# A change to a kernel

A Trainium2 kernel in raw Bass. Each change is traced through the code before it is run; then its result is given, and at the end why.

## The inputs

From the reference program:

~~~python
D_MODEL = 1024
BATCH = 1
SEQ = 512
DEPTH = 1
N_HEADS = 8
HEAD_DIM = 64
ATTN_WIDTH = N_HEADS * HEAD_DIM
KV_LATENT = 128
IDX_HEADS = 4
IDX_DIM = 32
TOPK_MAX = 256
Q_BLOCK = 128
ATTN_SCALE = HEAD_DIM ** -0.5
IDX_W_SCALE = (IDX_HEADS ** -0.5) * (IDX_DIM ** -0.5)
POOL_WINDOWS = (2, 4, 8, 16)
POOL_GROUPS = 4
POOL_GROUP_DIM = 128
POOL_WIDTH = POOL_GROUPS * POOL_GROUP_DIM
N_EXPERTS = 32
TOP_K = 4
D_FF = D_MODEL // 2
MOE_BLOCK = 512
SWIGLU_LIMIT = 7.0
SWIGLU_ALPHA = 1.702
RMS_EPS = 1e-6
COL_WIDTHS = (ATTN_WIDTH, KV_LATENT, IDX_HEADS * IDX_DIM, IDX_DIM, IDX_HEADS, POOL_WIDTH, D_MODEL, D_MODEL)
IN_WIDTH = sum(COL_WIDTHS)
SPLIT_OFFSETS = tuple(int(v) for v in np.cumsum(COL_WIDTHS)[:-1])
kernel_name = 'hybrid_dsa_pool_moe_adaln'
_drawn_inputs = setup_inputs
def setup_inputs(seed: int = 0) -> dict:
    key = jax.random.key(seed)
    ks = jax.random.split(key, 24)
    f32 = jnp.float32
    nrm = lambda k, shp, s: jax.random.normal(k, shp, f32) * s
    D = D_MODEL
    return {
        'x': nrm(ks[0], (BATCH, SEQ, D), 1.0),
        'c': nrm(ks[1], (BATCH, D), 1.0),
        'norm1_g': 1.0 + nrm(ks[2], (DEPTH, D), 0.05),
        'norm2_g': 1.0 + nrm(ks[3], (DEPTH, D), 0.05),
        'w_ada': nrm(ks[4], (DEPTH, D, 6 * D), 0.5 * D ** -0.5),
        'b_ada': nrm(ks[5], (DEPTH, 6 * D), 0.02),
        'w_in': nrm(ks[6], (DEPTH, D, IN_WIDTH), D ** -0.5),
        'kv_norm_g': 1.0 + nrm(ks[7], (DEPTH, KV_LATENT), 0.05),
        'w_uk': nrm(ks[8], (DEPTH, KV_LATENT, N_HEADS, HEAD_DIM), HEAD_DIM ** -0.5),
        'w_uv': nrm(ks[9], (DEPTH, KV_LATENT, N_HEADS, HEAD_DIM), KV_LATENT ** -0.5),
        'w_pool': nrm(ks[10], (DEPTH, POOL_GROUPS, POOL_GROUP_DIM, POOL_GROUP_DIM), POOL_GROUP_DIM ** -0.5),
        'pool_scale': 1.0 + nrm(ks[11], (DEPTH, POOL_WIDTH), 0.1),
        'w_a_up': nrm(ks[12], (DEPTH, ATTN_WIDTH, D), ATTN_WIDTH ** -0.5),
        'w_b_up': nrm(ks[13], (DEPTH, POOL_WIDTH, D), POOL_WIDTH ** -0.5),
        'w_out': nrm(ks[14], (DEPTH, D, D), D ** -0.5),
        'w_router': nrm(ks[15], (DEPTH, D, N_EXPERTS), D ** -0.5),
        'b_router': nrm(ks[16], (DEPTH, N_EXPERTS), 0.01),
        'w_gu': nrm(ks[17], (DEPTH, N_EXPERTS, D, 2 * D_FF), D ** -0.5),
        'b_gu': nrm(ks[18], (DEPTH, N_EXPERTS, 2 * D_FF), 0.02),
        'w_down': nrm(ks[19], (DEPTH, N_EXPERTS, D_FF, D), D_FF ** -0.5),
        'b_down': nrm(ks[20], (DEPTH, N_EXPERTS, D), 0.02),
        'final_g': 1.0 + nrm(ks[21], (D,), 0.05),
    }
def setup_inputs(seed=0):
    import zlib
    import numpy as np
    out = dict(_drawn_inputs(seed))
    spreads = {}
    factors = {'norm1_g': 2.991,
     'kv_norm_g': 4.879,
     'b_router': 11.006,
     'b_gu': 8.0,
     'b_down': 23.288,
     'norm2_g': 2.769}
    for name, (base, spread) in spreads.items():
        noise = np.random.default_rng([zlib.crc32(name.encode()), seed]).standard_normal(out[name].shape)
        drawn = base * np.exp(spread * noise) if base else spread * noise
        out[name] = __import__('jax').numpy.asarray(drawn.astype(out[name].dtype))
    for name, factor in factors.items():
        out[name] = (out[name] * factor).astype(out[name].dtype)
    return out
~~~

## The kernel

This version passes the check below. Parts that the changes do not touch are left out, as marked.

~~~python
from contextlib import ExitStack
import concourse.bass as bass
from concourse import mybir
from concourse.alu_op_type import AluOpType as ALU
F32 = mybir.dt.float32
BF16 = mybir.dt.bfloat16
F32R = mybir.dt.float32r
U32 = mybir.dt.uint32
ACT = mybir.ActivationFunctionType
AX = mybir.AxisListType
P = 128
T, D = 512, 1024
C = T // P
KD = D // P
H, HD = 8, 64
AW = H * HD
LAT = 128
IH, IDIM = 4, 32
PG = 4
WINDOWS = (2, 4, 8, 16)
PAD = 16
PW = PG * P
NE, TOPK, DFF = 32, 4, 512
KF = DFF // P
LIMIT, ALPHA, EPS = 7.0, 1.702, 1e-6
K_SEL = min(256, T // 4)
SCALE = HD ** -0.5
IDX_SCALE = (IH ** -0.5) * (IDIM ** -0.5)
COL_Q, COL_TOK = 0, AW
TOKW = LAT + IH * IDIM + IDIM + IH
COL_POOL = COL_TOK + TOKW
COL_GA = COL_POOL + PW
COL_GB = COL_GA + D
MASKED = -1e38
TAKEN = -3e38
HIDDEN = -1e30
NOWHERE = 4096.0
SLOTS = 96
HX = D + NE
CH = 512
GK = 2
GP = KD // GK
NG = 4
def trunk(nc, x, c, norm1_g, norm2_g, w_ada, b_ada, w_in, kv_norm_g, w_uk, w_uv, w_pool, pool_scale,
# ... lines 45 to 47 left out
    with ctx:
        def sb(name, shape, dt=F32):
            return ctx.enter_context(nc.sbuf_tensor(name, shape, dt))
        def sem(name):
            return ctx.enter_context(nc.semaphore(name))
        h2_dram = nc.dram_tensor("h2_rows", (T, HX), F32).ap()
        y_dram = nc.dram_tensor("moe_rows", (T, D), F32).ap()
        ada_dram = nc.dram_tensor("ada_rows", (4, D), F32).ap()
        ring = sb("ring", [P, 4, 4096])
        X = sb("X", [P, C, D])
        mix = sb("mix", [P, 4096])
        attn = sb("attn", [P, 5184])
        small = sb("small", [P, 2048])
        apad = sb("apad", [P, PG, PAD + T])
        T3 = sb("T3", [P, 3, T])
        ckv = sb("ckv", [P, C, LAT])
        wi = sb("wi", [P, C, IH])
        uvp = sb("uvp", [P, H, P])
        maskb = sb("maskb", [P, 1280])
        icnt = sb("icnt", [P, PG, PAD])
        ident = sb("ident", [P, P])
        ones = sb("ones", [P, P])
        iota = sb("iota", [P, P])
        tri = sb("tri", [P, P], BF16)
        onesb = sb("onesb", [P, P], BF16)
        tokid = sb("tokid", [P, C, 3], BF16)
# ... lines 74 to 81 left out
        wr = sb("wr", [P, KD, NE])
        br = sb("br", [NE, 1])
# ... lines 84 to 91 left out
        rankm = sb("rankm", [P, C, NE])
# ... lines 93 to 97 left out
        WC = sb("WC", [P, 2])
        iug = sb("iug", [P, 2], U32)
        ius = sb("ius", [P, 2], U32)
        ps = ctx.enter_context(nc.psum_tensor("ps", [P, 8, CH], F32))
        early = ExitStack()
        hT = early.enter_context(nc.sbuf_tensor("hT", [P, KD, T], F32))
        area_a = early.enter_context(nc.sbuf_tensor("area_a", [P, 4096], F32))
        area_b = early.enter_context(nc.sbuf_tensor("area_b", [P, 4096], F32))
        early.close()
        late = sb("late", [P, 4, T])
        xhl = sb("xhl", [P, 2, KD, slots], F32R)
        whl = sb("whl", [P, NG, 2, GK, CH], F32R)
        q_latT = area_a[:, :].rearrange("p (h t) -> p h t", h=H)
        xn = area_a[:, :].rearrange("p (c d) -> p c d", c=C)
# ... lines 112 to 114 left out
        h2 = area_a[:, :].rearrange("p (c d) -> p c d", c=C)
# ... lines 116 to 118 left out
        h2T = hT
# ... lines 120 to 125 left out
        g2b = attn[:, 3072:4096]
# ... lines 127 to 141 left out
        ss3, rstd3, ss4, rstd4 = (col[:, 32 + 4 * i:36 + 4 * i] for i in range(4))
        eps = col[:, 48:49]
        t8 = col[:, 49:57]
        lgT = attn[0:NE, 0:T]
        lr = attn[:, 640:640 + C * (NE + 8)].rearrange("p (c e) -> p c e", c=C)
        ex = attn[:, 512:512 + C * NE].rearrange("p (c e) -> p c e", c=C)
        OHN = 16
        oh = attn[:, 2048:3072].bitcast(BF16).rearrange("p (i s) -> p i s", i=OHN)
        b3 = small[0:3 * NE, 0:512].bitcast(BF16)
        braw = late[0:3 * NE, 0:2, :].rearrange("p a t -> p (a t)")
        bres = late[0:3 * NE, 2:4, :].rearrange("p a t -> p (a t)")
        XG = apad[:, :, :].rearrange("p g t -> p (g t)").rearrange("p (b d) -> p b d", b=2)
        xgT = mix[:, 0:KD * slots].rearrange("p (k s) -> p k s", k=KD)
        Y = mix[:, 1024:3072].rearrange("p (b d) -> p b d", b=2)
# ... lines 156 to 165 left out
        zero = area_b[:, 0:512]
        def ada_piece(j):
            return w_ada[0, :, j * CH:(j + 1) * CH].rearrange("(p k) n -> p k n", k=KD)
        def in_piece(at, width):
            return w_in[0, :, at:at + width].rearrange("(k p) n -> p k n", p=P)
        PIECES = ([("a", j, ada_piece(j)) for j in range(4)]
# ... lines 172 to 181 left out
        FR = 4
        NFP = len(PIECES)
        place = {(k, i): n for n, (k, i, _) in enumerate(PIECES)}
        LAST_JOB = {("tok", 0): ("tok", C - 1), ("q", 0): ("q", 3), ("pool", 0): ("pool", PG - 1),
# ... lines 186 to 188 left out
        def piece(kind, i=0):
            s = place[kind, i] % FR
            src = PIECES[place[kind, i]][2]
            k, n = src.shape[1], src.shape[2]
            return ring[:, s, 0:k * n].rearrange("p (k n) -> p k n", k=k)
        JOBS = ([("sv", 0, "D"), ("uk", 0, "A")]
# ... lines 195 to 214 left out
        for ch in range(C):
            JOBS += [("out", 2 * ch, "D"), ("out", 2 * ch + 1, "D")]
            if ch:
                JOBS += [("h2T", 2 * ch - 2, "A"), ("h2T", 2 * ch - 1, "A")]
        JOBS += [("h2T", 6, "A"), ("h2T", 7, "A"), ("rout", 0, "A"), ("rt", 0, "D"), ("rank", 0, "D"),
                 ("ix", 0, "D"), ("ix", 1, "D")]
        number = {(k, i): n for n, (k, i, _) in enumerate(JOBS)}
        emptied = [sum(1 for j in JOBS[:n + 1] if j[2] == JOBS[n][2]) for n in range(len(JOBS))]
        NJ = len(JOBS)
        def bank(kind, i=0):
            return ps[:, number[kind, i] % 8, :]
        piece_in = [sem(f"piece_in{i}") for i in range(4)]
        acc_ok = sem("acc_ok")
        job_done = sem("job_done")
        by_act, by_vec = sem("by_act"), sem("by_vec")
        c_in, x_in, sv_in, kvg_in = sem("c_in"), sem("x_in"), sem("sv_in"), sem("kvg_in")
        uk_in, uv_in, pool_in, wr_in, bg_in = (sem("uk_in"), sem("uv_in"), sem("pool_in"),
                                               sem("wr_in"), sem("bg_in"))
        brow_in, row_out, rows_in, g2_in = sem("brow_in"), sem("row_out"), sem("rows_in"), sem("g2_in")
        h2_out, wt_out, zero_out = sem("h2_out"), sem("wt_out"), sem("zero_out")
# ... lines 235 to 243 left out
        ss3_ok, h2_ok = sem("ss3_ok"), sem("h2_ok")
# ... lines 245 to 249 left out
        b3_ok = sem("b3_ok")
# ... lines 251 to 255 left out
        hi_ok, lo_ok = sem("hi_ok"), sem("lo_ok")
        granule_used = sem("granule_used")
# ... lines 258 to 266 left out
        OVER = (T - 1) // slots
# ... lines 268 to 270 left out
        def rows(dram):
            return dram.rearrange("(c p) d -> p c d", p=P)
        def spread(row, n=D):
            return row.rearrange("(o n) -> o n", o=1).broadcast_to([P, n])
        def expert_pieces(e):
            gu = w_gu[0, bass.ds(e, 1), :, :].rearrange("a (k p) n -> p (a k) n", p=P)
            dn = w_down[0, bass.ds(e, 1), :, :].rearrange("a (k p) n -> p (a k) n", p=P)
            return gu[:, :, 0:DFF], gu[:, :, DFF:2 * DFF], dn
        SG, SU, SD = (NFP - 4) % FR, (NFP - 3) % FR, ((NFP - 2) % FR, (NFP - 1) % FR)
        gate_w, up_w = (ring[:, s, :].rearrange("p (k n) -> p k n", k=KD) for s in (SG, SU))
        down_w = [ring[:, s, :].rearrange("p (k n) -> p k n", k=KF) for s in SD]
        front_of = [sum(1 for n in range(NFP) if n % FR == s) for s in range(FR)]
        def came(eng, slot, n):
            eng.wait_ge(piece_in[slot], n * 16 + 16 * (front_of[slot] + 1))
        def turned(b):
            return ps[:, b, :].rearrange("p (k s) -> p k s", k=4)[:, :, 0:slots]
        block = ctx.enter_context(nc.Block())
        @block.sync
        def _(sp):
# ... lines 290 to 294 left out
            def used(n):
                kind, i, _ = PIECES[n]
                if kind == "a":
                    sp.wait_ge(acc_ok, i + 1)
                else:
                    sp.wait_ge(job_done, number[LAST_JOB[kind, i]] + 1)
# ... lines 301 to 313 left out
            def load_gate(e):
                sp.wait_ge(lo_ok, e * 2 * GP - GP)
                sp.dma_start(gate_w, expert_pieces(e)[0]).then_inc(piece_in[SG], 16)
            def load_rest(e, b, first=False, last=False):
                sp.wait_ge(lo_ok, e * 2 * GP)
                sp.dma_start(up_w, expert_pieces(e)[1]).then_inc(piece_in[SU], 16)
                if not last:
                    load_gate(e + 1)
                if not first:
                    sp.wait_ge(dn_done, e - 1)
                sp.dma_start(down_w[b], expert_pieces(e)[2]).then_inc(piece_in[SD[b]], 16)
# ... lines 325 to 336 left out
                        sp.wait_ge(ov_go, r * NE + e + 1)
                        for d_, s_ in zip((gate_w, up_w, down_w[0]), expert_pieces(e)):
                            sp.dma_start(d_, s_).then_inc(ov_w, 16)
            sp.wait_ge(b3_ok, 1)
            sp.dma_start(bdn, b_down[0].rearrange("e (a n) -> e a n", a=2)).then_inc(bd_in, 16)
            sp.dma_start(fgb, spread(final_g)).then_inc(fg_in, 16)
            sp.wait_ge(moe_done, 1)
# ... lines 344 to 349 left out
        def _(pool):
            chain = [0]
            def link(ins):
                chain[0] += 1
                ins.then_inc(pool_chain, 1)
                pool.wait_ge(pool_chain, chain[0])
# ... lines 356 to 416 left out
            for half in range(2):
                pool.dma_start(ada_half[half],
                               b_ada[0, 2 * D:6 * D].rearrange("(r a n) -> r a n", r=4, a=2)[:, half, :]
                               ).then_inc(brow_in, 16)
            pool.wait_ge(by_vec, emptied[number["row", 11]])
            for half in range(2):
                pool.dma_start(ada_dram.rearrange("r (a n) -> r a n", a=2)[:, half, :],
                               ada_half[half]).then_inc(row_out, 16)
            pool.wait_ge(row_out, 32)
            pool.wait_ge(job_done, number["V", C - 1] + 1)
            pool.dma_start(g1b, spread(ada_dram[0])).then_inc(rows_in, 16)
            pool.dma_start(sh2b, spread(ada_dram[1])).then_inc(rows_in, 16)
            pool.dma_start(A2b, spread(ada_dram[2])).then_inc(rows_in, 16)
            pool.dma_start(n2b, spread(norm2_g[0])).then_inc(rows_in, 16)
            pool.wait_ge(job_done, number["B", KD - 1] + 1)
            link(nc.gpsimd.memset(zero, 0.0))
            yz = y_dram.rearrange("(p a) (b n) -> p (a b) n", a=T // P, n=CH)
            for j in range(8):
                pool.dma_start(yz[:, j, :], zero).then_inc(zero_out, 16)
            pool.wait_ge(job_done, number["A", KD - 1] + 1)
            link(nc.gpsimd.memset(XG[:, :, :], 0.0))
            for ch in range(C):
                pool.wait_ge(h2_ok, ch + 1)
                pool.dma_start(rows(h2_dram)[:, ch, 0:D], h2[:, ch, :]).then_inc(h2_out, 16)
            pool.wait_ge(ss3_ok, C)
            pool.dma_start(g2b, spread(ada_dram[3])).then_inc(g2_in, 16)
            pool.wait_ge(job_done, number["rout", 0] + 1)
            for part in range(3):
                pool.dma_start(braw[part * NE:(part + 1) * NE, :], b_gu[0]).then_inc(bg_in, 16)
            pool.wait_ge(bg_in, 48)
            link(nc.gpsimd.tensor_copy(b3, braw))
            link(nc.gpsimd.tensor_tensor(bres, braw, b3, ALU.subtract))
            nc.gpsimd.tensor_copy(b3[NE:2 * NE, :], bres[NE:2 * NE, :])
            link(nc.gpsimd.tensor_copy(b3[2 * NE:3 * NE, :], bres[2 * NE:3 * NE, :]))
            link(nc.gpsimd.tensor_tensor(braw[2 * NE:3 * NE, :], bres[2 * NE:3 * NE, :],
                                         b3[2 * NE:3 * NE, :], ALU.subtract))
            nc.gpsimd.tensor_copy(b3[2 * NE:3 * NE, :], braw[2 * NE:3 * NE, :]).then_inc(b3_ok, 1)
            pool.wait_ge(b3_ok, 1)
            pool.wait_ge(wt_ok, 1)
            pool.dma_start(rows(h2_dram)[:, :, D:HX], wth[:, :, :]).then_inc(wt_out, 16)
            last_row = pool.to_reg(T - 1)
            def gather(b, done):
                pool.indirect_dma_start(out=XG[0:slots, b, :], out_offset=None, in_=h2_dram,
                                        in_offset=bass.IndirectOffsetOnAxis(ap=iug[0:slots, b:b + 1], axis=0),
                                        bounds_check=last_row, oob_is_err=False).then_inc(done, 16)
            def scatter(b, which, done):
                pool.indirect_dma_start(out=y_dram, in_=Y[0:slots, b, :], in_offset=None,
                                        out_offset=bass.IndirectOffsetOnAxis(ap=which, axis=0),
                                        bounds_check=last_row, oob_is_err=False,
                                        compute_op=ALU.add).then_inc(done, 16)
# ... lines 467 to 473 left out
            def wait_apart(s_, value):
                pool.wait_ge(s_, value)
                pool.sem_inc(pool_steps, 1)
            def gather_ahead(e, b):
                wait_apart(wc_ok, e + 1)
                nc.gpsimd.tensor_copy(iug[:, b:b + 1], idx[:, bass.ds(e + 2, 1)]).then_inc(iug_ok, 1)
                wait_apart(iug_ok, e + 1)
                gather(b, xg_in[b])
            def add_rows(e, b, first=False):
                if not first:
                    wait_apart(y_added, e * 16)
                nc.gpsimd.tensor_copy(ius[:, b:b + 1], idx[:, bass.ds(e, 1)]).then_inc(ius_ok, 1)
                pool.wait_ge(ius_ok, e + 1)
                wait_apart(y_ok, e + 1)
                scatter(b, ius[0:slots, b:b + 1], y_added)
# ... lines 489 to 514 left out
        def _(act):
            chain = [0]
            def link(ins):
                chain[0] += 1
                ins.then_inc(act_chain, 1)
                act.wait_ge(act_chain, chain[0])
            def job(kind, i=0):
                act.wait_ge(job_done, number[kind, i] + 1)
                return bank(kind, i)
# ... lines 524 to 549 left out
            def index_chunk(ch):
                n = P * (ch + 1)
                for h in range(IH):
                    src = job("idx", 4 * ch + h)
                    if relus[0] >= 2:
                        act.wait_ge(relu_used, relus[0] - 1)
                    nc.scalar.activation(relu[:, relus[0] % 2, 0:n], src[:, 0:n], ACT.Relu).then_inc(by_act, 1)
                    relus[0] += 1
# ... lines 558 to 569 left out
            for g in range(8):
# ... lines 571 to 582 left out
                nc.scalar.activation(o_latT[:, 4 * hh:4 * hh + 4, :].rearrange("p h q -> p (h q)"),
                                     job("O", g), ACT.Copy).then_inc(by_act, 1)
                if hh:
                    nc.scalar.activation(oT[:, :, ch * P:(ch + 1) * P],
                                         job("V", ch).rearrange("p (a q) -> p a q", a=4),
                                         ACT.Copy).then_inc(by_act, 1)
            for m in range(KD):
                src = job("ga", m)
                if m >= 2:
                    act.wait_ge(by_vec, emptied[number["A", m - 2]])
                nc.scalar.activation(relu[:, m % 2, :], src, ACT.Tanh, scale=0.5).then_inc(by_act, 1)
            def h2T_copy(ch):
                for half in range(2):
                    nc.scalar.activation(h2T[:, 4 * half:4 * half + 4, ch * P:(ch + 1) * P],
                                         job("h2T", 2 * ch + half).rearrange("p (k t) -> p k t", k=4),
                                         ACT.Copy).then_inc(by_act, 1)
            for ch in range(C):
                act.wait_ge(by_vec, emptied[number["out", 2 * ch + 1]])
                link(nc.scalar.activation(sq, X[:, ch, :], ACT.Square, accum_out=ss3[:, ch:ch + 1]))
                nc.scalar.activation(ss3[:, ch:ch + 1], ss3[:, ch:ch + 1], ACT.Sqrt, scale=1.0 / D,
                                     bias=eps).then_inc(ss3_ok, 1)
                if ch:
                    h2T_copy(ch - 1)
            h2T_copy(C - 1)
            act.wait_ge(wr_in, 32)
            nc.scalar.activation(lgT, job("rout")[0:NE, :], ACT.Identity, bias=br[:, 0:1]).then_inc(by_act, 1)
            act.wait_ge(nm_ok, 1)
            for ch in range(C):
                nc.scalar.activation(ex[:, ch, :], lg[:, ch, 0:NE], ACT.Exp, bias=nm1[:, ch:ch + 1]).then_inc(ex_ok, 1)
            def xgT_copy(ok):
                nc.scalar.activation(xgT[:, 0:4, :], turned(4), ACT.Copy)
                nc.scalar.activation(xgT[:, 4:8, :], turned(5), ACT.Copy).then_inc(ok, 1)
            def rows_high(e):
                act.wait_ge(tx_done, e + 1)
                nc.scalar.activation(xhl[:, 0, 0:4, :], turned(4), ACT.Copy)
                nc.scalar.activation(xhl[:, 0, 4:8, :], turned(5), ACT.Copy).then_inc(xh_ok, 1)
            def weights_high(e, up, first=False):
                came(act, SU if up else SG, e)
                w = up_w if up else gate_w
                for j in range(GP):
                    if not first:
                        act.wait_ge(granule_used, e * 2 * GP + (up * GP + j - NG + 1))
                    nc.scalar.activation(whl[:, j % NG, 0, :, :], w[:, j * GK:(j + 1) * GK, :],
                                         ACT.Copy).then_inc(hi_ok, 1)
            def tanh_gate(e):
                act.wait_ge(gt_ok, e + 1)
                nc.scalar.activation(th, gt, ACT.Tanh, scale=0.5 * ALPHA).then_inc(th_ok, 1)
            def token_weights(e, b):
                nc.scalar.activation(WC[0:slots, b:b + 1], XG[0:slots, b, bass.ds(e + D, 1)], ACT.Copy).then_inc(wc_ok, 1)
            def weighted(e, b, reused=True):
                act.wait_ge(dn_done, e + 1)
                if reused:
                    act.wait_ge(y_added, e * 16 - 16)
                act.wait_ge(wt_ok, 1)
                nc.scalar.activation(Y[0:slots, b, 0:CH], ps[0:slots, 2, :], ACT.Copy, scale=WC[0:slots, b:b + 1])
                nc.scalar.activation(Y[0:slots, b, CH:D], ps[0:slots, 3, :], ACT.Copy,
                                     scale=WC[0:slots, b:b + 1]).then_inc(y_ok, 1)
            def actT_copy(e):
                act.wait_ge(ta_done, e + 1)
                nc.scalar.activation(actT[:, :, :], turned(6), ACT.Copy).then_inc(actT_ok, 1)
            def expert(e, b, reused=True, last=False):
                weights_high(e, 1)
                tanh_gate(e)
                if not last:
                    weights_high(e + 1, 0)
                    rows_high(e + 1)
                weighted(e - 1, 1 - b, reused)
                actT_copy(e)
                if not last:
                    act.wait_ge(y_ok, e)
                    token_weights(e + 1, 1 - b)
            act.wait_ge(h2_out, 16 * C)
            act.wait_ge(zero_out, 16 * 8)
            weights_high(0, 0, first=True)
            rows_high(0)
            token_weights(0, 0)
            weights_high(0, 1)
# ... lines 660 to 697 left out
        def _(dve):
            chain = [0]
            def link(ins):
                chain[0] += 1
                ins.then_inc(dve_chain, 1)
                dve.wait_ge(dve_chain, chain[0])
            def job(kind, i=0):
                dve.wait_ge(job_done, number[kind, i] + 1)
                return bank(kind, i)
# ... lines 707 to 786 left out
            def ada_rows(j):
                r, half = (j - 4) // 2, (j - 4) % 2
                row = small[32 * r:32 * r + 1, 1536 * half:1536 * half + CH]
                v.tensor_tensor(row, job("row", j)[32 * r:32 * r + 1, :], row, ALU.add).then_inc(by_vec, 1)
# ... lines 791 to 820 left out
            for m in range(KD):
                b_ = job("A", m)
                dve.wait_ge(by_act, emptied[number["ga", m]])
                t = relu[:, m % 2, :]
                link(v.scalar_tensor_tensor(out=t, in0=t, scalar=1.0, in1=b_, op0=ALU.add, op1=ALU.mult))
                v.tensor_tensor(mT[:, m, :], mT[:, m, :], t, ALU.add).then_inc(by_vec, 1)
            dve.wait_ge(rows_in, 64)
            link(v.scalar_tensor_tensor(out=A2b, in0=A2b, scalar=1.0, in1=n2b, op0=ALU.add, op1=ALU.mult))
            def h2_rows(ch):
                dve.wait_ge(ss3_ok, ch + 1)
                link(v.reciprocal(rstd3[:, ch:ch + 1], ss3[:, ch:ch + 1]))
                link(v.scalar_tensor_tensor(out=h2[:, ch, :], in0=X[:, ch, :], scalar=rstd3[:, ch:ch + 1],
                                            in1=A2b, op0=ALU.mult, op1=ALU.mult))
                v.tensor_tensor(h2[:, ch, :], h2[:, ch, :], sh2b, ALU.add).then_inc(h2_ok, 1)
            for ch in range(C):
                if ch:
                    h2_rows(ch - 1)
                for half in range(2):
# ... lines 839 to 843 left out
                    v.tensor_tensor(X[:, ch, sl], X[:, ch, sl], t, ALU.add).then_inc(by_vec, 1)
            dve.wait_ge(by_vec, emptied[number["out", 2 * C - 1]])
            h2_rows(C - 1)
            v.tensor_copy(lg[:, :, 0:NE], job("rt")[:, 0:C * NE].rearrange("p (c e) -> p c e", c=C)).then_inc(by_vec, 1)
            dve.wait_ge(by_vec, emptied[number["rt", 0]])
            for ch in range(C):
                last = v.max(out=m8[:, ch, :], in_=lg[:, ch, 0:NE])
            link(last)
            v.tensor_scalar(nm1[:, :], m8[:, :, 0], -1.0, None, ALU.mult).then_inc(nm_ok, 1)
            link(v.memset(m8[:, :, TOPK:8], MASKED))
            for ch in range(C):
# ... lines 855 to 874 left out
            def token_rows(b_, lo, n):
                b_ = b_.rearrange("p (e a) -> p e a", a=3)
                v.tensor_scalar(ixa[:, 0, lo:lo + n], b_[:, :, 2], -NOWHERE, NOWHERE, ALU.mult, ALU.add)
                link(v.tensor_scalar(ixa[:, 1, lo:lo + n], b_[:, :, 0], float(P), None, ALU.mult))
                link(v.tensor_tensor(ixa[:, 1, lo:lo + n], b_[:, :, 1], ixa[:, 1, lo:lo + n], ALU.add))
                return v.tensor_tensor(idx[:, lo:lo + n], ixa[:, 0, lo:lo + n], ixa[:, 1, lo:lo + n], ALU.add)
            for e in range(NE):
                for ch in range(C):
                    n = e * C + ch
                    if n >= OHN:
                        dve.wait_ge(oh_used, n // C - OHN // C + 1)
                    v.tensor_scalar(oh[:, n % OHN, :], iota[:, :], rankm[:, ch, e:e + 1], None,
                                    ALU.is_equal).then_inc(oh_ok, 1)
                if e == 3:
                    dve.wait_ge(oh_used, 2)
                    token_rows(bank("ix", 0)[:, 0:6], 0, 2).then_inc(idx_ok, 1)
            dve.wait_ge(oh_used, NE)
            token_rows(bank("ix", 1)[:, 0:3 * (NE - 2)], 2, NE - 2).then_inc(idx_ok, 1)
            def weights_low(e, up):
                w = up_w if up else gate_w
                for j in range(GP):
                    dve.wait_ge(hi_ok, e * 2 * GP + (up * GP + j + 1))
                    v.tensor_tensor(whl[:, j % NG, 1, :, :], w[:, j * GK:(j + 1) * GK, :], whl[:, j % NG, 0, :, :],
                                    ALU.subtract).then_inc(lo_ok, 1)
            def rows_low(e):
                dve.wait_ge(xh_ok, e + 1)
                for half in range(2):
                    ks = slice(4 * half, 4 * half + 4)
                    last = v.tensor_tensor(xhl[:, 1, ks, :], turned(4 + half), xhl[:, 0, ks, :], ALU.subtract)
                last.then_inc(xl_ok, 1)
            def expert(e, last=False):
                weights_low(e, 1)
                dve.wait_ge(granule_used, e * 2 * GP + GP)
                v.tensor_scalar(gt, ps[0:slots, 0, :], LIMIT, None, ALU.min).then_inc(gt_ok, 1)
                if not last:
                    weights_low(e + 1, 0)
                dve.wait_ge(granule_used, e * 2 * GP + 2 * GP)
                v.tensor_scalar(up1, ps[0:slots, 1, :], LIMIT, -LIMIT, ALU.min, ALU.max).then_inc(up_ok, 1)
                dve.wait_ge(up_ok, e + 1)
                v.scalar_tensor_tensor(out=up1, in0=up1, scalar=1.0, in1=gt, op0=ALU.add,
                                       op1=ALU.mult).then_inc(prod_ok, 1)
                if not last:
                    rows_low(e + 1)
                dve.wait_ge(prod_ok, e + 1)
                dve.wait_ge(th_ok, e + 1)
                v.scalar_tensor_tensor(out=av, in0=th, scalar=1.0, in1=up1, op0=ALU.add,
                                       op1=ALU.mult).then_inc(av_ok, 1)
            weights_low(0, 0)
            rows_low(0)
            with dve.Fori(0, NE - 1) as e:
                expert(e)
            expert(NE - 1, last=True)
            most = dve.value_load(cmaxi[0:1, 0:1], min_val=0, max_val=T)
            with dve.If(most > slots):
                with dve.Fori(0, OVER) as r:
                    v.tensor_scalar(rankm[:, :, :], rankm[:, :, :], -float(slots), None, ALU.add).then_inc(ov_rk, 1)
                    dve.wait_ge(ov_rk, r + 1)
                    dve.sem_inc(dve_steps, 1)
                    with dve.Fori(0, NE) as e:
                        n = r * NE + e
                        dve.wait_ge(ov_go, n + 1)
                        for ch in range(C):
                            last = v.tensor_scalar(oh[:, ch, :], iota[:, :], rankm[:, ch, bass.ds(e, 1)], None,
                                                   ALU.is_equal)
                        last.then_inc(ov_oh, 1)
                        dve.wait_ge(ov_ix, n + 1)
                        b_ = ps[:, 7, :]
                        v.tensor_scalar(ixa[:, 0, 0:1], b_[:, 2:3], -NOWHERE, NOWHERE, ALU.mult, ALU.add)
                        v.tensor_scalar(ixa[:, 1, 0:1], b_[:, 0:1], float(P), None, ALU.mult).then_inc(ov_i1, 1)
                        dve.wait_ge(ov_i1, n * 2 + 1)
                        v.tensor_tensor(ixa[:, 1, 0:1], b_[:, 1:2], ixa[:, 1, 0:1], ALU.add).then_inc(ov_i1, 1)
# ... lines 946 to 968 left out
            def result(ch):
                dve.wait_ge(ss4_ok, ch + 1)
                link(v.reciprocal(rstd4[:, ch:ch + 1], ss4[:, ch:ch + 1]))
                v.scalar_tensor_tensor(out=res[:, ch, :], in0=X[:, ch, :], scalar=rstd4[:, ch:ch + 1], in1=fgb,
                                       op0=ALU.mult, op1=ALU.mult).then_inc(res_ok, 1)
# ... lines 974 to 981 left out
        def _(pe):
            mm = nc.tensor.matmul
            def start(kind, i=0):
                n = number[kind, i]
                if n >= 8:
                    pe.wait_ge(by_act if JOBS[n - 8][2] == "A" else by_vec, emptied[n - 8])
                return bank(kind, i)
            def have(kind, i=0):
                n = place[kind, i]
                pe.wait_ge(piece_in[n % FR], 16 * (n // FR + 1))
                return piece(kind, i)
            def chain(out_, pairs, done=None, by=1, start_=True):
                for n, (a, b) in enumerate(pairs):
                    last = mm(out_, a, b, start=(n == 0 and start_), stop=(n == len(pairs) - 1))
                if done is not None:
                    last.then_inc(done, by)
                return last
            def emptied_by(kind, i=0):
                n = number[kind, i]
                pe.wait_ge(by_act if JOBS[n][2] == "A" else by_vec, emptied[n])
# ... lines 1002 to 1037 left out
            def index_chunk(ch):
                emptied_by("tr", C - 1)
                for h in range(IH):
                    b_ = start("idx", 4 * ch + h)
                    r = slice(IDIM * h, IDIM * (h + 1))
                    mm(b_[:, 0:P * (ch + 1)], qiT[r, ch * P:(ch + 1) * P], kiT[r, 0:P * (ch + 1)], start=True,
                       stop=True, tile_position=(IDIM * h, 0)).then_inc(job_done, 1)
            def by_feature(kind, i, w, m):
                b_ = start(kind, i)
                return chain(b_, [(w[:, k, m * P:(m + 1) * P], hT[:, k, :]) for k in range(KD)], job_done)
# ... lines 1048 to 1067 left out
            def ada_sum(j):
                b_ = start("row", j)
                pe.wait_ge(acc_ok, j + 1)
                mm(b_, ones[:, :], acc[j], start=True, stop=True).then_inc(job_done, 1)
# ... lines 1072 to 1112 left out
            def h2_turn(ch):
                pe.wait_ge(h2_ok, ch + 1)
                for half in range(2):
                    b_ = start("h2T", 2 * ch + half)
                    for k in range(4):
                        at = (4 * half + k) * P
                        last = nc.tensor.transpose(b_[:, k * P:(k + 1) * P], h2[:, ch, at:at + P], ident[:, :])
                    last.then_inc(job_done, 1)
            wo = [have("wo", half) for half in range(2)]
            for ch in range(C):
                for half in range(2):
                    b_ = start("out", 2 * ch + half)
# ... lines 1125 to 1127 left out
                    last.then_inc(job_done, 1)
                if ch:
                    h2_turn(ch - 1)
            h2_turn(C - 1)
            b_ = start("rout")
            emptied_by("h2T", 7)
            pe.wait_ge(wr_in, 32)
            chain(b_[0:NE, :], [(wr[:, k, :], h2T[:, k, :]) for k in range(KD)], job_done)
            b_ = start("rt")
            emptied_by("rout")
            for ch in range(C):
                last = nc.tensor.transpose(b_[:, ch * NE:(ch + 1) * NE], lgT[:, ch * P:(ch + 1) * P], ident[0:NE, 0:NE])
            last.then_inc(job_done, 1)
# ... lines 1141 to 1147 left out
            for part, lo, hi in ((0, 0, 2), (1, 2, NE)):
                b_ = start("ix", part)
                for e in range(lo, hi):
                    at = 3 * (e - lo)
                    for ch in range(C):
                        n = e * C + ch
                        pe.wait_ge(oh_ok, n + 1)
                        last = mm(b_[:, at:at + 3], oh[:, n % OHN, :], tokid[:, ch, :], start=(ch == 0), stop=(ch == C - 1))
                    last.then_inc(oh_used, 1)
            pe.wait_ge(idx_ok, 2)
            pe.wait_ge(b3_ok, 1)
            def turn_rows(b, done):
                for k in range(KD):
                    last = nc.tensor.transpose(ps[:, 4 + k // 4, (k % 4) * P:(k % 4) * P + slots],
                                               XG[0:slots, b, k * P:(k + 1) * P], ident[0:slots, 0:slots])
                last.then_inc(done, 1)
            def biases(e, half):
                pe.wait_ge(b3_ok, 1)
                mm(ps[0:slots, half, :], sel3[:, bass.ds(e, 1)].broadcast_to([3 * NE, slots]), b3[:, half * CH:(half + 1) * CH],
                   start=True, stop=False)
            def up_half(e, half, w, done):
                biases(e, half)
                for k in range(KD):
                    last = mm(ps[0:slots, half, :], xgT[:, k, :], w[:, k, :], start=False, stop=(k == KD - 1))
                last.then_inc(done, 1)
            def up_half_parts(e, half):
                biases(e, half)
                for j in range(GP):
                    pe.wait_ge(lo_ok, e * 2 * GP + (half * GP + j + 1))
                    for q in range(GK):
                        k = j * GK + q
                        for a, b in ((0, 0), (0, 1), (1, 0)):
                            last = mm(ps[0:slots, half, :], xhl[:, a, k, :], whl[:, j % NG, b, q, :], start=False,
                                      stop=(k == KD - 1 and a == 1))
                    last.then_inc(granule_used, 1)
            def turn_act(done):
                for k in range(KF):
                    last = nc.tensor.transpose(ps[:, 6, k * P:k * P + slots], av[:, k * P:(k + 1) * P],
                                               ident[0:slots, 0:slots])
                last.then_inc(done, 1)
            def down(w, done):
                for half in range(2):
                    for k in range(KF):
                        last = mm(ps[0:slots, 2 + half, :], actT[:, k, :], w[:, k, half * CH:(half + 1) * CH],
                                  start=(k == 0), stop=(k == KF - 1))
                last.then_inc(done, 1)
            def expert(e, b, half_e, first=False, last=False):
                pe.wait_ge(xl_ok, e + 1)
                for half in range(2):
                    up_half_parts(e, half)
                if not last:
                    pe.wait_ge(xg_in[1 - b], (half_e + b) * 16 + 16)
                    turn_rows(1 - b, tx_done)
                if not first:
                    pb = 1 - b
                    came(pe, SD[pb], half_e + b - 1)
                    pe.wait_ge(actT_ok, e)
                    if not isinstance(e, int) or e > 1:
                        pe.wait_ge(y_ok, e - 1)
                    down(down_w[pb], dn_done)
                pe.wait_ge(av_ok, e + 1)
                turn_act(ta_done)
# ... lines 1210 to 1223 left out
            with pe.If(most > slots):
                with pe.Fori(0, OVER) as r:
                    with pe.Fori(0, NE) as e:
                        n = r * NE + e
                        pe.wait_ge(ov_oh, n + 1)
                        for ch in range(C):
                            last = mm(ps[:, 7, 0:3], oh[:, ch, :], tokid[:, ch, :], start=(ch == 0), stop=(ch == C - 1))
                        last.then_inc(ov_ix, 1)
                        pe.wait_ge(ov_xg, n * 16 + 16)
                        turn_rows(0, ov_tx)
# ... lines 1234 to 1253 left out
_INS = ['x', 'c', 'norm1_g', 'norm2_g', 'w_ada', 'b_ada', 'w_in', 'kv_norm_g', 'w_uk', 'w_uv', 'w_pool',
        'pool_scale', 'w_a_up', 'w_b_up', 'w_out', 'w_router', 'b_router', 'w_gu', 'b_gu', 'w_down', 'b_down',
        'final_g']
def kernel(**inputs):
# ... lines 1258 to 1263 left out
    for name in _INS:
        a = _np.ascontiguousarray(inputs[name])
        arrays[f"in_{name}_dram"] = a
        args.append(nc.dram_tensor(f"in_{name}_dram", a.shape, _mybir.dt.from_np(a.dtype), kind="ExternalInput").ap())
    args.append(nc.dram_tensor("out_0_dram", (1, T, D), F32, kind="ExternalOutput").ap())
# ... lines 1269 to 1272 left out
~~~

## The check

Each version is built for the chip and then run in the instruction-level simulator with its race detector on. The run must end, and the outputs must be finite and agree with the reference within bounds. A version can fail by a data race, a semaphore race, a deadlock, NaN or inf, wrong values, a read of memory that it has not written, or a refusal by the build. The simulator fills memory that was never written with NaN and refuses most reads of bytes that still belong to an earlier tile.

## Change 1, to the kernel above

~~~diff
--- before.py
+++ after.py
@@ -67,7 +67,7 @@
         icnt = sb("icnt", [P, PG, PAD])
         ident = sb("ident", [P, P])
         ones = sb("ones", [P, P])
-        iota = sb("iota", [P, P])
+        iota = sb("iota", [P, P], BF16)
         tri = sb("tri", [P, P], BF16)
         onesb = sb("onesb", [P, P], BF16)
         tokid = sb("tokid", [P, C, 3], BF16)
@@ -101,11 +101,11 @@
         ps = ctx.enter_context(nc.psum_tensor("ps", [P, 8, CH], F32))
         early = ExitStack()
         hT = early.enter_context(nc.sbuf_tensor("hT", [P, KD, T], F32))
+        area_b = early.enter_context(nc.sbuf_tensor("area_b", [P, 4096], F32))
         area_a = early.enter_context(nc.sbuf_tensor("area_a", [P, 4096], F32))
-        area_b = early.enter_context(nc.sbuf_tensor("area_b", [P, 4096], F32))
         early.close()
         late = sb("late", [P, 4, T])
-        xhl = sb("xhl", [P, 2, KD, slots], F32R)
+        xhl = sb("xhl", [P, 2, KD, P], F32R)[:, :, :, 0:slots]
         whl = sb("whl", [P, NG, 2, GK, CH], F32R)
         q_latT = area_a[:, :].rearrange("p (h t) -> p h t", h=H)
         xn = area_a[:, :].rearrange("p (c d) -> p c d", c=C)
@@ -142,14 +142,14 @@
         ss3, rstd3, ss4, rstd4 = (col[:, 32 + 4 * i:36 + 4 * i] for i in range(4))
         eps = col[:, 48:49]
         t8 = col[:, 49:57]
-        lgT = attn[0:NE, 0:T]
+        lgT = T3[0:NE, 2, :]
         lr = attn[:, 640:640 + C * (NE + 8)].rearrange("p (c e) -> p c e", c=C)
         ex = attn[:, 512:512 + C * NE].rearrange("p (c e) -> p c e", c=C)
         OHN = 16
         oh = attn[:, 2048:3072].bitcast(BF16).rearrange("p (i s) -> p i s", i=OHN)
         b3 = small[0:3 * NE, 0:512].bitcast(BF16)
-        braw = late[0:3 * NE, 0:2, :].rearrange("p a t -> p (a t)")
-        bres = late[0:3 * NE, 2:4, :].rearrange("p a t -> p (a t)")
+        braw = T3[0:3 * NE, 0:2, :].rearrange("p a t -> p (a t)")
+        bres = uvp[0:3 * NE, :, :].rearrange("p a t -> p (a t)")
         XG = apad[:, :, :].rearrange("p g t -> p (g t)").rearrange("p (b d) -> p b d", b=2)
         xgT = mix[:, 0:KD * slots].rearrange("p (k s) -> p k s", k=KD)
         Y = mix[:, 1024:3072].rearrange("p (b d) -> p b d", b=2)
@@ -216,7 +216,9 @@
             JOBS += [("out", 2 * ch, "D"), ("out", 2 * ch + 1, "D")]
             if ch:
                 JOBS += [("h2T", 2 * ch - 2, "A"), ("h2T", 2 * ch - 1, "A")]
-        JOBS += [("h2T", 6, "A"), ("h2T", 7, "A"), ("rout", 0, "A"), ("rt", 0, "D"), ("rank", 0, "D"),
+            if ch > 1:
+                JOBS += [("rout", ch - 2, "A")]
+        JOBS += [("rout", 2, "A"), ("h2T", 6, "A"), ("h2T", 7, "A"), ("rout", 3, "A"), ("rt", 0, "D"), ("rank", 0, "D"),
                  ("ix", 0, "D"), ("ix", 1, "D")]
         number = {(k, i): n for n, (k, i, _) in enumerate(JOBS)}
         emptied = [sum(1 for j in JOBS[:n + 1] if j[2] == JOBS[n][2]) for n in range(len(JOBS))]
@@ -337,7 +339,7 @@
                         sp.wait_ge(ov_go, r * NE + e + 1)
                         for d_, s_ in zip((gate_w, up_w, down_w[0]), expert_pieces(e)):
                             sp.dma_start(d_, s_).then_inc(ov_w, 16)
-            sp.wait_ge(b3_ok, 1)
+            sp.wait_ge(job_done, number["rout", C - 1] + 1)
             sp.dma_start(bdn, b_down[0].rearrange("e (a n) -> e a n", a=2)).then_inc(bd_in, 16)
             sp.dma_start(fgb, spread(final_g)).then_inc(fg_in, 16)
             sp.wait_ge(moe_done, 1)
@@ -428,19 +430,6 @@
             pool.dma_start(sh2b, spread(ada_dram[1])).then_inc(rows_in, 16)
             pool.dma_start(A2b, spread(ada_dram[2])).then_inc(rows_in, 16)
             pool.dma_start(n2b, spread(norm2_g[0])).then_inc(rows_in, 16)
-            pool.wait_ge(job_done, number["B", KD - 1] + 1)
-            link(nc.gpsimd.memset(zero, 0.0))
-            yz = y_dram.rearrange("(p a) (b n) -> p (a b) n", a=T // P, n=CH)
-            for j in range(8):
-                pool.dma_start(yz[:, j, :], zero).then_inc(zero_out, 16)
-            pool.wait_ge(job_done, number["A", KD - 1] + 1)
-            link(nc.gpsimd.memset(XG[:, :, :], 0.0))
-            for ch in range(C):
-                pool.wait_ge(h2_ok, ch + 1)
-                pool.dma_start(rows(h2_dram)[:, ch, 0:D], h2[:, ch, :]).then_inc(h2_out, 16)
-            pool.wait_ge(ss3_ok, C)
-            pool.dma_start(g2b, spread(ada_dram[3])).then_inc(g2_in, 16)
-            pool.wait_ge(job_done, number["rout", 0] + 1)
             for part in range(3):
                 pool.dma_start(braw[part * NE:(part + 1) * NE, :], b_gu[0]).then_inc(bg_in, 16)
             pool.wait_ge(bg_in, 48)
@@ -452,6 +441,18 @@
                                          b3[2 * NE:3 * NE, :], ALU.subtract))
             nc.gpsimd.tensor_copy(b3[2 * NE:3 * NE, :], braw[2 * NE:3 * NE, :]).then_inc(b3_ok, 1)
             pool.wait_ge(b3_ok, 1)
+            pool.wait_ge(job_done, number["B", KD - 1] + 1)
+            link(nc.gpsimd.memset(zero, 0.0))
+            yz = y_dram.rearrange("(p a) (b n) -> p (a b) n", a=T // P, n=CH)
+            for j in range(8):
+                pool.dma_start(yz[:, j, :], zero).then_inc(zero_out, 16)
+            pool.wait_ge(job_done, number["A", KD - 1] + 1)
+            link(nc.gpsimd.memset(XG[:, :, :], 0.0))
+            for ch in range(C):
+                pool.wait_ge(h2_ok, ch + 1)
+                pool.dma_start(rows(h2_dram)[:, ch, 0:D], h2[:, ch, :]).then_inc(h2_out, 16)
+            pool.wait_ge(ss3_ok, C)
+            pool.dma_start(g2b, spread(ada_dram[3])).then_inc(g2_in, 16)
             pool.wait_ge(wt_ok, 1)
             pool.dma_start(rows(h2_dram)[:, :, D:HX], wth[:, :, :]).then_inc(wt_out, 16)
             last_row = pool.to_reg(T - 1)
@@ -591,11 +592,23 @@
                 if m >= 2:
                     act.wait_ge(by_vec, emptied[number["A", m - 2]])
                 nc.scalar.activation(relu[:, m % 2, :], src, ACT.Tanh, scale=0.5).then_inc(by_act, 1)
+            def weights_high(e, up, first=False):
+                came(act, SU if up else SG, e)
+                w = up_w if up else gate_w
+                for j in range(GP):
+                    if not first:
+                        act.wait_ge(granule_used, e * 2 * GP + (up * GP + j - NG + 1))
+                    nc.scalar.activation(whl[:, j % NG, 0, :, :], w[:, j * GK:(j + 1) * GK, :],
+                                         ACT.Copy).then_inc(hi_ok, 1)
             def h2T_copy(ch):
                 for half in range(2):
                     nc.scalar.activation(h2T[:, 4 * half:4 * half + 4, ch * P:(ch + 1) * P],
                                          job("h2T", 2 * ch + half).rearrange("p (k t) -> p k t", k=4),
                                          ACT.Copy).then_inc(by_act, 1)
+            def logits(ch):
+                act.wait_ge(wr_in, 32)
+                nc.scalar.activation(lgT[:, ch * P:(ch + 1) * P], job("rout", ch)[0:NE, 0:P], ACT.Identity,
+                                     bias=br[:, 0:1]).then_inc(by_act, 1)
             for ch in range(C):
                 act.wait_ge(by_vec, emptied[number["out", 2 * ch + 1]])
                 link(nc.scalar.activation(sq, X[:, ch, :], ACT.Square, accum_out=ss3[:, ch:ch + 1]))
@@ -603,9 +616,14 @@
                                      bias=eps).then_inc(ss3_ok, 1)
                 if ch:
                     h2T_copy(ch - 1)
+                if ch > 1:
+                    logits(ch - 2)
+            logits(C - 2)
             h2T_copy(C - 1)
-            act.wait_ge(wr_in, 32)
-            nc.scalar.activation(lgT, job("rout")[0:NE, :], ACT.Identity, bias=br[:, 0:1]).then_inc(by_act, 1)
+            act.wait_ge(h2_out, 16 * C)
+            act.wait_ge(zero_out, 16 * 8)
+            weights_high(0, 0, first=True)
+            logits(C - 1)
             act.wait_ge(nm_ok, 1)
             for ch in range(C):
                 nc.scalar.activation(ex[:, ch, :], lg[:, ch, 0:NE], ACT.Exp, bias=nm1[:, ch:ch + 1]).then_inc(ex_ok, 1)
@@ -616,14 +634,6 @@
                 act.wait_ge(tx_done, e + 1)
                 nc.scalar.activation(xhl[:, 0, 0:4, :], turned(4), ACT.Copy)
                 nc.scalar.activation(xhl[:, 0, 4:8, :], turned(5), ACT.Copy).then_inc(xh_ok, 1)
-            def weights_high(e, up, first=False):
-                came(act, SU if up else SG, e)
-                w = up_w if up else gate_w
-                for j in range(GP):
-                    if not first:
-                        act.wait_ge(granule_used, e * 2 * GP + (up * GP + j - NG + 1))
-                    nc.scalar.activation(whl[:, j % NG, 0, :, :], w[:, j * GK:(j + 1) * GK, :],
-                                         ACT.Copy).then_inc(hi_ok, 1)
             def tanh_gate(e):
                 act.wait_ge(gt_ok, e + 1)
                 nc.scalar.activation(th, gt, ACT.Tanh, scale=0.5 * ALPHA).then_inc(th_ok, 1)
@@ -651,9 +661,6 @@
                 if not last:
                     act.wait_ge(y_ok, e)
                     token_weights(e + 1, 1 - b)
-            act.wait_ge(h2_out, 16 * C)
-            act.wait_ge(zero_out, 16 * 8)
-            weights_high(0, 0, first=True)
             rows_high(0)
             token_weights(0, 0)
             weights_high(0, 1)
@@ -826,6 +833,12 @@
                 v.tensor_tensor(mT[:, m, :], mT[:, m, :], t, ALU.add).then_inc(by_vec, 1)
             dve.wait_ge(rows_in, 64)
             link(v.scalar_tensor_tensor(out=A2b, in0=A2b, scalar=1.0, in1=n2b, op0=ALU.add, op1=ALU.mult))
+            def weights_low(e, up):
+                w = up_w if up else gate_w
+                for j in range(GP):
+                    dve.wait_ge(hi_ok, e * 2 * GP + (up * GP + j + 1))
+                    v.tensor_tensor(whl[:, j % NG, 1, :, :], w[:, j * GK:(j + 1) * GK, :], whl[:, j % NG, 0, :, :],
+                                    ALU.subtract).then_inc(lo_ok, 1)
             def h2_rows(ch):
                 dve.wait_ge(ss3_ok, ch + 1)
                 link(v.reciprocal(rstd3[:, ch:ch + 1], ss3[:, ch:ch + 1]))
@@ -844,6 +857,7 @@
                     v.tensor_tensor(X[:, ch, sl], X[:, ch, sl], t, ALU.add).then_inc(by_vec, 1)
             dve.wait_ge(by_vec, emptied[number["out", 2 * C - 1]])
             h2_rows(C - 1)
+            weights_low(0, 0)
             v.tensor_copy(lg[:, :, 0:NE], job("rt")[:, 0:C * NE].rearrange("p (c e) -> p c e", c=C)).then_inc(by_vec, 1)
             dve.wait_ge(by_vec, emptied[number["rt", 0]])
             for ch in range(C):
@@ -883,19 +897,13 @@
                     n = e * C + ch
                     if n >= OHN:
                         dve.wait_ge(oh_used, n // C - OHN // C + 1)
-                    v.tensor_scalar(oh[:, n % OHN, :], iota[:, :], rankm[:, ch, e:e + 1], None,
+                    v.tensor_scalar(oh[:, n % OHN, 0:slots], iota[:, 0:slots], rankm[:, ch, e:e + 1], None,
                                     ALU.is_equal).then_inc(oh_ok, 1)
                 if e == 3:
                     dve.wait_ge(oh_used, 2)
                     token_rows(bank("ix", 0)[:, 0:6], 0, 2).then_inc(idx_ok, 1)
             dve.wait_ge(oh_used, NE)
             token_rows(bank("ix", 1)[:, 0:3 * (NE - 2)], 2, NE - 2).then_inc(idx_ok, 1)
-            def weights_low(e, up):
-                w = up_w if up else gate_w
-                for j in range(GP):
-                    dve.wait_ge(hi_ok, e * 2 * GP + (up * GP + j + 1))
-                    v.tensor_tensor(whl[:, j % NG, 1, :, :], w[:, j * GK:(j + 1) * GK, :], whl[:, j % NG, 0, :, :],
-                                    ALU.subtract).then_inc(lo_ok, 1)
             def rows_low(e):
                 dve.wait_ge(xh_ok, e + 1)
                 for half in range(2):
@@ -919,7 +927,6 @@
                 dve.wait_ge(th_ok, e + 1)
                 v.scalar_tensor_tensor(out=av, in0=th, scalar=1.0, in1=up1, op0=ALU.add,
                                        op1=ALU.mult).then_inc(av_ok, 1)
-            weights_low(0, 0)
             rows_low(0)
             with dve.Fori(0, NE - 1) as e:
                 expert(e)
@@ -934,7 +941,7 @@
                         n = r * NE + e
                         dve.wait_ge(ov_go, n + 1)
                         for ch in range(C):
-                            last = v.tensor_scalar(oh[:, ch, :], iota[:, :], rankm[:, ch, bass.ds(e, 1)], None,
+                            last = v.tensor_scalar(oh[:, ch, 0:slots], iota[:, 0:slots], rankm[:, ch, bass.ds(e, 1)], None,
                                                    ALU.is_equal)
                         last.then_inc(ov_oh, 1)
                         dve.wait_ge(ov_ix, n + 1)
@@ -1118,6 +1125,11 @@
                         at = (4 * half + k) * P
                         last = nc.tensor.transpose(b_[:, k * P:(k + 1) * P], h2[:, ch, at:at + P], ident[:, :])
                     last.then_inc(job_done, 1)
+            def router(ch):
+                b_ = start("rout", ch)
+                emptied_by("h2T", 2 * ch + 1)
+                pe.wait_ge(wr_in, 32)
+                chain(b_[0:NE, 0:P], [(wr[:, k, :], h2T[:, k, ch * P:(ch + 1) * P]) for k in range(KD)], job_done)
             wo = [have("wo", half) for half in range(2)]
             for ch in range(C):
                 for half in range(2):
@@ -1128,13 +1140,13 @@
                     last.then_inc(job_done, 1)
                 if ch:
                     h2_turn(ch - 1)
+                if ch > 1:
+                    router(ch - 2)
+            router(C - 2)
             h2_turn(C - 1)
-            b_ = start("rout")
-            emptied_by("h2T", 7)
-            pe.wait_ge(wr_in, 32)
-            chain(b_[0:NE, :], [(wr[:, k, :], h2T[:, k, :]) for k in range(KD)], job_done)
+            router(C - 1)
             b_ = start("rt")
-            emptied_by("rout")
+            emptied_by("rout", C - 1)
             for ch in range(C):
                 last = nc.tensor.transpose(b_[:, ch * NE:(ch + 1) * NE], lgT[:, ch * P:(ch + 1) * P], ident[0:NE, 0:NE])
             last.then_inc(job_done, 1)
@@ -1152,7 +1164,7 @@
                     for ch in range(C):
                         n = e * C + ch
                         pe.wait_ge(oh_ok, n + 1)
-                        last = mm(b_[:, at:at + 3], oh[:, n % OHN, :], tokid[:, ch, :], start=(ch == 0), stop=(ch == C - 1))
+                        last = mm(b_[0:slots, at:at + 3], oh[:, n % OHN, 0:slots], tokid[:, ch, :], start=(ch == 0), stop=(ch == C - 1))
                     last.then_inc(oh_used, 1)
             pe.wait_ge(idx_ok, 2)
             pe.wait_ge(b3_ok, 1)
@@ -1227,7 +1239,7 @@
                         n = r * NE + e
                         pe.wait_ge(ov_oh, n + 1)
                         for ch in range(C):
-                            last = mm(ps[:, 7, 0:3], oh[:, ch, :], tokid[:, ch, :], start=(ch == 0), stop=(ch == C - 1))
+                            last = mm(ps[0:slots, 7, 0:3], oh[:, ch, 0:slots], tokid[:, ch, :], start=(ch == 0), stop=(ch == C - 1))
                         last.then_inc(ov_ix, 1)
                         pe.wait_ge(ov_xg, n * 16 + 16)
                         turn_rows(0, ov_tx)
~~~

### Trace

1. Hunks in order.
- `iota` becomes BF16.
- `area_b` is placed before `area_a`. `xhl` is allocated 128 wide and viewed as `0:slots`.
- `lgT` moves to `T3[0:NE, 2, :]`, `braw` to `T3[.., 0:2]`, `bres` to `uvp`.
- JOBS gets four `rout` entries instead of one.
- SP waits on the last `rout` before `bdn`, not on `b3_ok`.
- Pool builds `b3` before the zero fill and the h2 stores.
- ACT gets `logits(ch)`, and `weights_high(0,0)` moves before `logits(C-1)`.
- DVE runs `weights_low(0,0)` before `rt`.
- `oh`, `iota` and the index matmuls are cut to `0:slots`, in the overflow path too.
- PE gets `router(ch)`.

2. Layout. Early tensors: `hT` 16 KiB at 0, `area_b` 16 to 32, `area_a` 32 to 48. Late tensors: `late` 4*512*4 = 8 KiB, `xhl` 2*8*128*4 = 8 KiB at 8 to 16, `whl` 4*2*2*512*4 = 32 KiB at 16 to 48. The sum is 48 KiB on both sides, so the overlay does not grow, and `iota` shrinks by 256 bytes. `whl` no longer touches `hT`. Granules 0 and 1 lie on `area_b`, granules 2 and 3 on `area_a`.

3. May `weights_high(0,0)` overwrite `h2` while it is still read? Its readers are the Pool stores and PE's `h2_turn`. ACT waits `h2_out` at 16*C = 64, the full count of four DMAs, and `h2T_copy(C-1)` has already waited for job h2T 7. DVE's last write of h2 precedes `h2_ok` 4. `zero` in `area_b` is covered by `zero_out` at 128. The `out` jobs precede h2T 6 and 7 on PE, and matmuls complete in order, so any operand of theirs is dead. PE's `router(C-1)` may still run, but reads `hT` at 0 to 16, disjoint from `whl`. Closed by the layout and those two waits.

4. Job order. Relative numbers: out 0,1; out 2,3 = 2,3; h2T 0,1 = 4,5; out 4,5 = 6,7; h2T 2,3 = 8,9; rout0 = 10; out 6,7 = 11,12; h2T 4,5 = 13,14; rout1 = 15; rout2 = 16; h2T 6,7 = 17,18; rout3 = 19; rt 20; rank 21; ix 22,23. PE runs ch=2: out, `h2_turn(1)`, `router(0)`; ch=3: out, `h2_turn(2)`, `router(1)`; then `router(2)`, `h2_turn(3)`, `router(3)`. That is the same order. ACT: copy1, logits0, copy2, logits1, logits2, copy3, logits3, matching the A entries, so the `by_act` counts mean what `emptied` says.

5. Can the bank waits cycle? rout0 waits for out 2, out 6 for out 3, h2T 4 for h2T 1, rout1 for out 5, rout2 for h2T 2, h2T 7 for rout0, rout3 for out 6, rank for h2T 4, ix 0 for h2T 5, ix 1 for rout1. Each is emptied by work that does not need the waiting job. DVE's `h2_rows(2)` needs `ss3_ok` 3, which ACT gives before copy1 and logits0. No cycle.

6. Does ACT's `h2_out` wait before logits3 close a cycle? Pool needs V, `bg_in`, B, A and `h2_ok` 4; none depends on logits3. DVE gives `h2_ok` 4, then waits `hi_ok` 1 to 4, which ACT raises without DVE (`first=True`). The gate piece comes from SP; its first load is left out. Then `rt` proceeds.

7. Early `lo_ok`: at 4, `load_gate(1)` may refill `gate_w` during routing. All four granules have then been read by ACT (`hi_ok`) and DVE (`lo_ok`). ACT's `came(..., 0)` has passed, so no partial count of two loads can satisfy it.

8. Router data: `emptied_by("h2T", 2*ch+1)` covers both halves of chunk ch. The chain writes `b_[0:NE, 0:P]` and ACT reads the same 128 columns. `rt` waits `emptied_by("rout", C-1)`, which covers all four `lgT` writes. `wr_in` is awaited on both engines.

9. Index matmuls write 96 partitions while `token_rows` still reads `bank("ix", 0)[:, 0:6]` on 128. Are partitions 96 to 127 unwritten? ix 0 shares its bank with h2T 5 (14), whose transposes fill 128 by 512. ix 1 shares with rout1 (15), only 32 partitions, but before it with out 5 (7), full width by its bank copy into `X`. Stale values are finite, and ordered by job_done. The Trainium skill's PSUM page says a first matmul clears bits on the quadrants it writes, here exactly three. The garbage index rows go through `idx` and `iug`, but gather and scatter use `iug[0:slots]` and `ius[0:slots]`. Harmless. In overflow, bank 7 rows above 96 likewise hold earlier data.

10. Banks shift by three because of the extra jobs. Could a fixed bank 0 to 6 of the expert phase hit an unread ix bank? PE waits `idx_ok` at 2, after DVE has issued both conversions, each incrementing on completion; older jobs are emptied before rt, rank and ix. Closed.

11. `iota` values 0 to 127 are exact in bf16, and the compare against an fp32 per-partition scalar is legal. Its writer is in left-out lines. The cut to `0:slots` removes only columns above 95, whose rows were never gathered.

12. `b3` early. `bres` in `uvp`: its reader is the V product, and Pool waits `job_done` for V C-1. `braw` in `T3[.., 0:2]` and `lgT` in `T3[.., 2]` are disjoint. Last readers of T3, and other users of `small[:, 0:512]` after V, are in left-out lines; the visible use of `small`, the ada rows, ends with `row_out` at 32. `lgT` leaves `attn`, which avoids whatever row operands live there. The `link` counts stay in program order, and `b3_ok` is awaited by PE.

13. SP's `bdn` wait loses `b3_ok`. SP has by then passed `lo_ok` waits of late experts; those descend from `hi_ok`, after ACT's `h2_out` wait, which Pool issues after its own `b3_ok` wait. So b3 is still ordered before `bdn`, and the h2T reads end with the last `rout`.

14. Weighing: no printed line gives a failure. The riskiest new access is the early `whl` write over `h2` and `zero`, closed by `act.wait_ge(h2_out, 16 * C)`, `zero_out` and the h2T 7 job wait. The remaining doubt is T3, `small` and the iota writer in left-out lines. The forecast is that the version passes.

Verdict before the run: it passes the check (chance of passing: 77 in 100).

### Result

The version passed the check.

## Why change 1 passed

A near version failed with a data race:

~~~text
RaceCondition: Single-core race (core 0)
WRITE(whl) without proper synchronization with prior op READ(hT) which is PE instruction #677, but this WRITE is only synchronized with PE instructions through #669.
Prior Instruction I-3859 :  PE Matmult out=[dt.float32@ps_set+1024:[[4096, 32], [1, 128]]] in=[dt.float32@hT_set+3968:[[4096, 128], [1, 128]], dt.float32@wr_set+224:[[256, 128], [1, 32]]] start_tensor_calc=False stop_tensor_calc=True tile_size=(128, 32) tile_position=(0, 0)  update:S[job_done]++1
[cut]
~~~

From that version to this one:

~~~diff
--- before.py
+++ after.py
@@ -106,5 +106,5 @@
         early.close()
         late = sb("late", [P, 4, T])
-        xhl = sb("xhl", [P, 2, KD, slots], F32R)
+        xhl = sb("xhl", [P, 2, KD, P], F32R)[:, :, :, 0:slots]
         whl = sb("whl", [P, NG, 2, GK, CH], F32R)
         q_latT = area_a[:, :].rearrange("p (h t) -> p h t", h=H)
~~~

The easiest place to break is ACT's `weights_high(0, 0, first=True)`, now issued before `logits(C - 1)`. ACT has then waited for job h2T 7 but not for the last `rout`, so PE may still be reading `hT` in `router(C - 1)`. No wait orders the two. The layout keeps them apart.

`hT` fills bytes 0 to 16384 of the overlay. `late` takes 8192 bytes and `xhl`, now `[P, 2, KD, P]`, another 8192, so `whl` starts at 16384.

In the near version `xhl` had 96 columns, 6144 bytes, and `whl` started at 14336. The high half of granule 0, bytes 14336 to 18432, covered the last 2048 bytes of `hT`. The message names the read `hT_set+3968` with `wr_set+224`: k = 7, tokens 384 to 511, the last matmul of `router(3)`, at bytes 15872 to 16384. PE #677 lies 8 past #669, which fits KD matmuls after the last transpose. The writer is likely ACT's first copy, since the low half starts at 18432.

The original kernel had the same overlap but was safe: ACT waited in `job("rout")` before writing `whl`. The deciding rule, that a write over bytes that another engine's earlier instruction reads needs an ordering after that read, comes from the message; the byte placement comes from the code. The chip was not run.

The trace in hindsight. The forecast was right. Step 3 decided it, resting on step 2's layout: "PE's `router(C-1)` may still run, but reads `hT` at 0 to 16, disjoint from `whl`". That is the pair in the near version's message. Step 14 ranked the write over `h2` and `zero` as riskier, and that pair is closed by the `h2_out`, `zero_out` and h2T 7 waits. Steps 11 and 12 rested on left-out lines: the writer of `iota`, the last readers of `T3` and `uvp`, and other users of `small`. The pass settles those doubts for the simulator's run only. Whether the run entered the overflow branch is not shown, so step 9's remark on it stays open.

To carry over. When a write into an overlaid buffer is moved ahead of the wait for the last reader of the old tensors, add up the byte offsets of every tensor in the overlay, because a narrower tensor placed before it can slide the write onto bytes still being read.
